# A change to a kernel

A Trainium2 kernel in raw Bass. Each change is traced through the code before it is run; then its result is given, and at the end why.

## The inputs

From the reference program:

~~~python
D_MODEL = 1024
BATCH = 1
SEQ = 256
DEPTH = 2
N_MIXERS = 2
N_A = (DEPTH + 1) // 2
N_B = DEPTH // 2
LRU_WIDTH = D_MODEL
N_LRU_BLOCKS = 4
LRU_BLOCK = LRU_WIDTH // N_LRU_BLOCKS
CONV_WIDTH = 4
LRU_C = 8.0
A_MIN = 0.9
A_MAX = 0.999
HEAD_DIM = 64
N_HEADS = D_MODEL // HEAD_DIM
Q_BLOCK = 128
D_FF = int(math.ceil(8 * D_MODEL / 3 / 256)) * 256
RMS_EPS = 1e-6
DEPTH_2 = 1
MOBA_HEADS = 8
MOBA_HEAD_DIM = 64
MOBA_BLOCK = 256
MOBA_TOPK = 3
MOBA_Q_CHUNK = 64
DIFF_HEADS = 4
DIFF_HEAD_DIM = 64
ATTN_Q_BLOCK = 128
ROPE_THETA = 10000.0
N_GROUPS = 4
EXPERTS_PER_GROUP = 8
N_EXPERTS = N_GROUPS * EXPERTS_PER_GROUP
EXPERT_TOPK = 2
D_EXPERT = 512
NORM_EPS = 1e-6
NEG_INF = -1e30
MOBA_WIDTH = MOBA_HEADS * MOBA_HEAD_DIM
DIFF_QK_WIDTH = DIFF_HEADS * 2 * DIFF_HEAD_DIM
DIFF_V_WIDTH = DIFF_HEADS * 2 * DIFF_HEAD_DIM
_SEGMENTS = (MOBA_WIDTH, MOBA_WIDTH, MOBA_WIDTH, DIFF_QK_WIDTH, DIFF_QK_WIDTH, DIFF_V_WIDTH, D_MODEL, D_MODEL)
IN_WIDTH = sum(_SEGMENTS)
def setup_inputs(seed=0):
    out = dict(first_inputs(seed))
    for name, value in second_inputs(seed + 1).items():
        if name != "x":
            out[name + "_2"] = value
    return out
def setup_inputs(seed=0):
    import zlib
    import numpy as np
    out = dict(_drawn_inputs(seed))
    spreads = {}
    factors = {'lru_gate_b': 8.0,
     'b_ada_2': 3.224,
     'norm1_g_2': 8.0,
     'lambda_q1_2': 8.0,
     'lambda_k1_2': 8.0,
     'lambda_k2_2': 8.0,
     'diff_subln_g_2': 8.0,
     'norm2_g_2': 5.242,
     'b_group_2': 7.684,
     'b_expert_2': 8.0,
     'final_g_2': 2.949}
    for name, (base, spread) in spreads.items():
        noise = np.random.default_rng([zlib.crc32(name.encode()), seed]).standard_normal(out[name].shape)
        drawn = base * np.exp(spread * noise) if base else spread * noise
        out[name] = jnp.asarray(drawn.astype(out[name].dtype))
    for name, factor in factors.items():
        out[name] = (out[name] * factor).astype(out[name].dtype)
    return out
~~~

## The kernel

This version passes the check below. Parts that the changes do not touch are left out, as marked.

~~~python
from contextlib import ExitStack
import numpy as np
import concourse.bass as bass
from concourse import mybir
F32 = mybir.dt.float32
F32R = mybir.dt.float32r
BF16 = mybir.dt.bfloat16
I32 = mybir.dt.int32
ALU = mybir.AluOpType
ACT = mybir.ActivationFunctionType
AX_X = mybir.AxisListType.X
P = 128
SEQ = 256
D = 1024
KC = D // P
TC = SEQ // P
D_FF = 2816
FFN_COLS = 256
FFN_STEPS = D_FF // FFN_COLS
HEADS = 16
HD = 64
N_EXP, N_GRP, GRP = 32, 4, 8
D_EXP = 512
EC = D_EXP // P
SLOTS = 2 * SEQ
SC = SLOTS // P
WIN = 64
SLOT_PAD = SLOTS + WIN
EPS = 1e-6
SCALE = HD ** -0.5
NEG = -1e30
LAM_INIT = 0.2
HALF = KC // 2
C_ID, C_AFTER, C_BEFORE, C_ONES, C_ROT, C_STICK, C_NEG = 0, 128, 256, 384, 512, 640, 1024
# ... lines 35 to 37 left out
N_ROUTE = N_GRP + N_EXP
R_MIX, R_FFN, R_BIN, R_CW, R_CB, R_GB, R_LAM, R_BOUT, R_FIN1, N_ROWS_A = 0, 16, 32, 48, 80, 88, 104, 112, 120, 128
R_N1, R_N2, R_FIN, R_ADA, R_SUB, N_ROWS_B = 0, 8, 16, 24, 72, 73
UNITS = (["rec0", "rec1", "gates", "gb0", "gb1", "lo0", "lo1"] + [f"ffn0_{i}" for i in range(FFN_STEPS)]
         + ["q0", "q1", "k0", "k1", "v0", "v1", "wo0", "wo1"] + [f"ffn1_{i}" for i in range(FFN_STEPS)]
         + ["qm", "km", "vm", "qd", "kd", "vd", "gm0", "gm1", "gd0", "gd1", "pm", "pd", "out0", "out1"])
RING = [n for n in UNITS if not n.startswith("ffn")]
PLACES = 3
UNIT = 4096
FFN_UNIT = 6144
MATRIX = 4096
EXPERT = 3 * MATRIX
EXPERT_SLOTS = 3
LAST_PARTS = 4
SUM_BANK = (7, 0, 0, 0, 0, 0, 0, 4)
EXP_LN_TABLE = 6
PART_PAIRS = ((0, 0), (1, 0), (0, 1))
TILES = ([f"rec{i}" for i in range(4)] + [f"gate{n}_{g}" for n in range(2) for g in range(2)] + ["gb0"]
# ... lines 56 to 59 left out
         + [f"ym{i}" for i in range(4)] + [f"yd{i}" for i in range(4)])
TILE_NO = {n: i for i, n in enumerate(TILES)}
SUMMED = [n for n in UNITS if n[:2] in ("lo", "wo") or n[:3] in ("ffn", "out")]
LAST_TILE = {"rec0": "rec1", "rec1": "rec3", "gb0": "gb1", "gb1": "gb3", "gates": "gate3_1", "q0": "q1", "q1": "q3", "k0": "k1",
             "k1": "k3", "v0": "v1", "v1": "v3", "qm": "qm1", "km": "km1", "vm": "vm1", "qd": "qd1", "kd": "kd1", "vd": "vd1",
# ... lines 65 to 70 stand in the diff
    return SUMMED.index(name) + 1
ADA_UNITS = 12
ADA_GROUP = 4
ADA_EARLY = 10
def program(nc, a, mod_dram, out):
    with ExitStack() as ctx:
        def sb(name, shape, dt=F32):
# ... lines 78 to 84 stand in the diff
        ring_a = wbuf[:, 6 * MATRIX:9 * MATRIX]
        xT = sb("xT", [P, KC, SEQ])
        with nc.sbuf_tensor("big_parts", [P, 2048 + 9728], F32R) as big_parts:
            pass
        with nc.sbuf_tensor("big_half", [P, 2 * (2048 + 9728)], BF16) as big_half:
# ... lines 90 to 93 left out
        with nc.sbuf_tensor("rstd_half", [P, 2 * SEQ], BF16) as count_half:
# ... lines 95 to 98 left out
        small = sb("small", [P, 400])
# ... lines 100 to 104 left out
        ps = ctx.enter_context(nc.psum_tensor("ps", [P, 8, 512], F32))
        ident = cst[:, C_ID:C_ID + P]
        after = cst[:, C_AFTER:C_AFTER + P]
        before = cst[:, C_BEFORE:C_BEFORE + P]
        ones = cst[:, C_ONES:C_ONES + P]
# ... lines 110 to 115 left out
        def flat(lo, n):
            return big[:, lo:lo + n]
        def fm(lo, k=KC):
            return flat(lo, k * SEQ).rearrange("p (k t) -> p k t", k=k)
        hT = fm(0)
        WORK = 2048
# ... lines 122 to 138 left out
        qm, km = fm(WORK, 4), fm(WORK + 1024, 4)
        vm = flat(WORK + 2048, 1024).rearrange("p (c f) -> p c f", c=TC)
        gd = fm(WORK + 1024)
        qd, kd = fm(WORK + 3072, 4), fm(WORK + 4096, 4)
        vd = flat(WORK + 5120, 1024).rearrange("p (c f) -> p c f", c=TC)
        gm = fm(WORK + 6144)
# ... lines 145 to 170 left out
        hidT = flat(4608, 2 * P).rearrange("p (j s) -> p j s", j=2)
        yE = [flat(512 * q, 512) for q in range(2)]
        comb = [flat(1024 + 256 * q, SEQ) for q in range(2)]
        comb_t = [flat(1536 + 256 * q, SEQ) for q in range(2)]
        row_slot, row_slot_t = flat(4864, SEQ // WIN * N_EXP), flat(1536, SEQ // WIN * N_EXP)
# ... lines 176 to 181 stand in the diff
            return cols[:, i:i + 1]
# ... lines 183 to 192 left out
        tile_done = sem("tile_done")
# ... lines 194 to 197 left out
        h_part, h_ready = sem("h_part"), sem("h_ready")
# ... lines 199 to 204 left out
        fh_hi, fh_lo, fg_hi, fg_lo, fu_hi, fu_lo, fd_hi, fd_lo = (
            sem(n) for n in ("fh_hi", "fh_lo", "fg_hi", "fg_lo", "fu_hi", "fu_lo", "fd_hi", "fd_lo"))
# ... lines 207 to 209 left out
        mod_ready = sem("mod_ready")
# ... lines 211 to 218 stand in the diff
        part_done, part_ev, row_sq, half_ms, row_rstd, logit_read, zero_ready, h2_hi, h2_lo = (
# ... lines 220 to 225 left out
        gu_loaded = [sem(f"gu_loaded{i}") for i in range(EXPERT_SLOTS)]
        d_loaded = [sem(f"d_loaded{i}") for i in range(EXPERT_SLOTS)]
        def steps(name):
            return [sem(f"{name}_first"), sem(f"{name}_more")]
# ... lines 230 to 235 stand in the diff
            sem(n) for n in ("y2_done", "fin_add", "fin_sq", "fin_half", "fin_rstd", "fin_ev", "stored"))
        def unit_view(name):
            at = RING.index(name) % PLACES * UNIT
            v = ring_a[:, at:at + UNIT]
            if name == "gates":
                return v.rearrange("p (g n c d) -> p g n c d", g=2, n=4, c=2)
# ... lines 242 to 247 stand in the diff
                    v[:, 4096:6144].rearrange("p (k f) -> p k f", k=2))
        def ffn_part(i, k):
            return [parts[:, (2 * i + q) * 2048:(2 * i + q + 1) * 2048].rearrange("p (k f) -> p k f", k=k) for q in range(2)]
# ... lines 251 to 280 left out
        def wait_unit(eng, name):
            s, n = load_count[name]
            eng.wait_ge(a_loaded[s], 16 * n)
        def wait_used(eng, name):
            if name in SUMMED:
                eng.wait_ge(unit_summed, summed_by(name))
            elif name in GATE_UNITS:
                eng.wait_ge(gate_done, 2 * GATE_UNITS.index(name) + 2)
            else:
                eng.wait_ge(tile_done, TILE_NO[LAST_TILE[name]] + 1)
        def wait_tile(eng, name):
            eng.wait_ge(tile_done, TILE_NO[name] + 1)
# ... lines 293 to 303 left out
        def window(start, w):
            at = nc.s_assert_within(start + w * WIN, 0, SLOTS, skip_runtime_bounds_check_because="w * WIN is less than the expert's slots, which end by SLOTS, or w is 0")
# ... lines 306 to 311 left out
        def load_gate_up(eng, s, e):
            for m, w in enumerate(("w_gate_2", "w_up_2")):
                eng.dma_start(gu_place[s][:, m], a[w][0, bass.ds(e, 1)].rearrange("e (p k) f -> p (e k) f", k=KC)).then_inc(gu_loaded[s], 16)
        def load_down(eng, s, e):
            eng.dma_start(d_place[s], a["w_down_2"][0, bass.ds(e, 1)].rearrange("e p k f -> p (e k) f")).then_inc(d_loaded[s], 16)
        block = ctx.enter_context(nc.Block())
        @block.sync
        def _(sp):
            sp.dma_start(xT[:], a["x"].rearrange("p (k t) -> p k t", k=KC)).then_inc(x_in, 16)
            def load_unit(name):
                n = RING.index(name)
                if n >= PLACES:
                    wait_used(sp, RING[n - PLACES])
# ... lines 325 to 333 left out
            def load_ffn(layer, i, slot, free=None):
                g, u, dn = ffn_views(slot)
                if free is not None:
                    sp.wait_ge(fu_lo, free)
# ... lines 338 to 368 left out
            for name in ("km", "vm"):
# ... lines 370 to 385 stand in the diff
                sp.wait_ge(down_done[0], e + 1)
                load_down(sp, s, e + EXPERT_SLOTS)
# ... lines 388 to 398 left out
            for j in range(LAST_PARTS):
                ks = slice(j * KC // LAST_PARTS, (j + 1) * KC // LAST_PARTS)
                for m, w in enumerate(("w_gate_2", "w_up_2")):
                    sp.dma_start(gu_place[s][:, m, ks], a[w][0, e].rearrange("(p k) f -> p k f", k=KC)[:, ks]).then_inc(last_loaded[j], 16)
            sp.wait_ge(down_done[0], e + 1 - EXPERT_SLOTS)
# ... lines 404 to 412 left out
        def _(pool):
            wait_used(pool, f"ffn0_{FFN_STEPS - 1}")
# ... lines 415 to 420 left out
            for v, at in enumerate((gain[:, 1], ada[:, 24:32], ada[:, 40:48])):
                pool.dma_start(mod_dram[v].rearrange("(k p) -> p k", p=P), at, allow_slow_non_contiguous=True).then_inc(mod_stored, 16)
# ... lines 423 to 428 left out
            for i, q in enumerate((0, 2, 1, 3)):
                pool.wait_ge(h2_hi, i + 1)
                nc.gpsimd.tensor_tensor(turned_at(h2_part[1], q), turned_at(h2tok, q), turned_at(h2_part[0], q).bitcast(F32), ALU.subtract).then_inc(h2_lo, 1)
# ... lines 432 to 450 left out
        def _(act):
            n_chain = [0]
            def link(ins):
                n_chain[0] += 1
                ins.then_inc(act_ch, 1)
                act.wait_ge(act_ch, n_chain[0])
# ... lines 457 to 483 left out
            nc.scalar.activation(small[:, 272:280], small[:, 272:280], ACT.Ln, bias=1.0).then_inc(sp8_ready, 1)
            def split_g(slot, loads):
                act.wait_ge(fi_loaded[slot], 32 * loads)
                nc.scalar.activation(fg_part[0], ffn_views(slot)[0], ACT.Copy).then_inc(fg_hi, 1)
            def split_u(slot):
                nc.scalar.activation(fu_part[0], ffn_views(slot)[1], ACT.Copy).then_inc(fu_hi, 1)
            def first_split(layer):
                if layer:
                    act.wait_ge(unit_summed, summed_by(f"ffn{layer - 1}_{FFN_STEPS - 1}"))
# ... lines 493 to 524 left out
            for hf in range(2):
                act.wait_ge(tanh_kept, hf + 1)
                half = tb[:, HALF * hf:HALF * hf + HALF]
                nc.scalar.activation(half, half, ACT.Sqrt).then_inc(mult_done, 1)
            def ffn_norm(n, layer):
                norm_square(n)
                norm_root(n)
# ... lines 532 to 537 stand in the diff
                def step(s, n, loads, next_loads, before=True):
                    if next_loads is not None:
                        act.wait_ge(ffn_g, n + 1)
                        split_g(1 - s, next_loads)
                    else:
# ... lines 543 to 551 stand in the diff
                    if before:
                        act.wait_ge(unit_summed, n - base + summed - 1)
                    nc.scalar.activation(fd_part[0], ffn_views(s)[2], ACT.Copy).then_inc(fd_hi, 1)
                if layer:
# ... lines 556 to 579 left out
            def soft(c):
# ... lines 581 to 585 left out
                nc.scalar.activation(sk[c % 4], sk[c % 4], ACT.Ln, bias=1.0).then_inc(soft_done, 1)
            def weights(c):
                act.wait_ge(suf_done, c + 1)
                nc.scalar.activation(sk[c % 4], z_banks(c), ACT.Exp).then_inc(w_done, 1)
# ... lines 590 to 598 left out
            norm_square(4)
            norm_root(4)
# ... lines 601 to 614 stand in the diff
            copy_pair("vd1", vd[:, 1])
            act.wait_ge(mod_ready, 4)
            nc.scalar.activation(small[:, 300:302], small[:, 298:300], ACT.Exp).then_inc(mod_ready, 1)
# ... lines 618 to 623 left out
            def pt_copy(u):
                act.wait_ge(t_done, u + 1)
                if u >= 2:
                    act.wait_ge(av_done, pair_of(u - 2) + 1)
# ... lines 628 to 640 stand in the diff
                    pt_copy(2 * c + 1)
# ... lines 642 to 644 left out
                    av_copy(c - 1)
# ... lines 646 to 654 stand in the diff
                c, hf = q // 2, q % 2
# ... lines 656 to 662 left out
            nc.scalar.activation(small[:, 294:296], small[:, 294:296], ACT.Exp, scale=-0.5).then_inc(row_rstd, 1)
            act.wait_ge(row_rstd, 1)
            for i, q in enumerate(order):
                rows, scale = ps[:, q, :].rearrange("t (p k) -> t p k", k=KC), small[:, 294 + q // 2:295 + q // 2]
                nc.scalar.activation(turned_at(h2tok, q), rows, ACT.Identity, scale=scale)
                nc.scalar.activation(turned_at(h2_part[0], q), rows, ACT.Identity, scale=scale).then_inc(h2_hi, 1)
            for c in range(TC):
                act.wait_ge(gmax_done, 1)
                ins = nc.scalar.activation(small[:, 100 + 4 * c:104 + 4 * c], small[:, 36 * c:36 * c + 4], ACT.Exp,
                                           bias=small[:, 96 + c:97 + c], accum_out=small[:, 110 + c:111 + c])
            ins.then_inc(gexp_done, 1)
            for q in range(4):
                nc.scalar.activation(x_tok[:, q // 2, (q % 2) * 512:(q % 2 + 1) * 512], ps[:, q, :], ACT.Copy).then_inc(rows_kept, 1)
            act.wait_ge(m2_ready, 1)
            nc.scalar.activation(small[:, 114:116], small[:, 112:114], ACT.Exp).then_inc(e2_done, 1)
            act.wait_ge(mod_turned, 16)
            for k in range(KC):
                act.wait_ge(gather_pe, k + 1)
                nc.scalar.activation(xs[:, k, 0:SLOTS], ps[:, k % 4, :], ACT.Identity, scale=turned_mod[:, k:k + 1],
                                     bias=turned_mod[:, KC + k:KC + k + 1]).then_inc(gather_ev, 1)
            act.wait_ge(spread_pe, 1)
            nc.scalar.activation(slot_bc, ps[:, 0, :], ACT.Identity, bias=1.0).then_inc(spread_ev, 1)
            act.wait_ge(spread_pe, 2)
            nc.scalar.activation(weight_bc, ps[:, 1, :], ACT.Copy).then_inc(spread_ev, 1)
            act.wait_ge(info_ready, 1)
            def act_window(q, count):
                act.wait_ge(gu_done[q], count + (1 if q else 1 + EXPERT_SLOTS))
# ... lines 690 to 708 left out
        def _(dve):
            n_chain = [0]
            def link(ins):
                n_chain[0] += 1
                ins.then_inc(dve_ch, 1)
                dve.wait_ge(dve_ch, n_chain[0])
# ... lines 715 to 742 left out
            def subtract(lo, whole, hi, hi_sem, count, done):
                dve.wait_ge(hi_sem, count)
                nc.vector.tensor_tensor(lo, whole, hi.bitcast(F32), ALU.subtract).then_inc(done, 1)
# ... lines 746 to 815 left out
            def ffn_norm(n, layer, gains):
# ... lines 817 to 820 left out
                nc.vector.nop().then_inc(h_ready, KC)
# ... lines 822 to 827 left out
            def add_residual(last):
                wait_used(dve, last)
# ... lines 830 to 835 stand in the diff
                    if following:
# ... lines 837 to 842 stand in the diff
                    nc.vector.tensor_copy(hid_part[s][0], hid[:, s]).then_inc(ffn_hid_hi, 1)
                    subtract(hid_part[s][1], hid[:, s], hid_part[s][0], ffn_hid_hi, n + 1, ffn_hid_lo)
# ... lines 845 to 850 stand in the diff
                    step(0, 2 * j + base + 2)
                step(1, base + FFN_STEPS - 2)
                step(0, base + FFN_STEPS - 1, following=False)
            ffn_norm(1, 0, lambda k: col(R_FFN + k))
# ... lines 855 to 857 left out
            def ada_product(u, j):
                w, at = ada_place[u % 2][:, j], ADA_GROUP * u + j
# ... lines 860 to 870 left out
            def soft_plus(c):
                dve.wait_ge(soft_done, c + 1)
                nc.vector.scalar_tensor_tensor(out=sk[c % 4], in0=z_banks(c), scalar=0.0, in1=sk[c % 4], op0=ALU.max, op1=ALU.add).then_inc(sp_done, 1)
            def o_copy(c):
                dve.wait_ge(o_done, c + 1)
                nc.vector.tensor_copy(hT[:, c], ps[:, 4 + c % 2, 0:256]).then_inc(o_evac, 1)
# ... lines 877 to 891 left out
            nc.vector.scalar_tensor_tensor(out=gain[:, 1], in0=ada[:, 32:40], scalar=1.0, in1=cols[:, N_ROWS_A + R_N2:N_ROWS_A + R_N2 + 8],
                                           op0=ALU.add, op1=ALU.mult).then_inc(mod_ready, 2)
# ... lines 894 to 896 left out
            for i in range(2):
                link(nc.vector.tensor_tensor(small[:, 2 * i * HD:(2 * i + 1) * HD], small[:, 2 * i * HD:(2 * i + 1) * HD],
                                             small[:, (2 * i + 1) * HD:(2 * i + 2) * HD], ALU.mult))
# ... lines 900 to 909 stand in the diff
                    wait_tile(dve, f"rot{r}")
# ... lines 911 to 914 left out
                    wait_evac(dve, f"rot{r}")
# ... lines 916 to 921 stand in the diff
            def masked_max(s):
# ... lines 923 to 939 left out
            def norm_diff(u):
# ... lines 941 to 946 left out
                for q, (lo, hi) in enumerate(((0, 128), (128, 384))):
# ... lines 948 to 953 stand in the diff
                if c < 4:
                    norm_head(2 * c)
# ... lines 956 to 969 stand in the diff
            nc.vector.reduce_sum(shift_w, route_t.rearrange("p k n -> p n k"), AX_X)
            nc.vector.tensor_tensor(w_route, w_route, gain[:, 1].unsqueeze(2).to_broadcast([P, KC, WIN]), ALU.mult).then_inc(route_sum, 1)
            for i in range(4):
                wait_tile(dve, f"ym{i}")
# ... lines 974 to 981 stand in the diff
                wait_evac(dve, f"ym{i}")
                g2 = gd[:, 2 * i:2 * i + 2]
# ... lines 984 to 989 stand in the diff
                                                         scalar=ada[:, at + k:at + k + 1], in1=xT[:, k], op0=ALU.mult, op1=ALU.add)
                    if k % 2 == 1:
                        ins.then_inc(x_ready, 1)
            wait_used(dve, "out1")
# ... lines 994 to 1009 left out
            V.tensor_scalar(sm(292, 2), sm(288, 4).rearrange("p (c h) -> p h c", c=TC)[:, 0], 1.0 / D, EPS, ALU.mult, ALU.add).then_inc(half_ms, 1)
            dve.wait_ge(part_done, 1)
            V.tensor_copy(part_logits, ps[:, 4, 0:SEQ]).then_inc(part_ev, 1)
# ... lines 1013 to 1110 left out
            def add_rows(c, hf):
                at = x_tok[:, c, hf * 512:(hf + 1) * 512]
                V.tensor_tensor(at, ps[:, 4 + 2 * c + hf, :], at, ALU.add).then_inc(fin_add, 1)
            def half_mean(c):
                dve.wait_ge(fin_sq, 2 * c + 1)
                V.tensor_scalar(small[:, 292 + c:293 + c], small[:, 288 + 2 * c:289 + 2 * c], 1.0 / D, EPS, ALU.mult, ALU.add).then_inc(fin_half, 1)
# ... lines 1117 to 1125 left out
            for c in range(TC):
                dve.wait_ge(fin_rstd, c + 1)
                dve.wait_ge(fin_add, 2 * TC)
                for hf in range(2):
                    at = (slice(None), c, slice(hf * 512, (hf + 1) * 512))
                    V.scalar_tensor_tensor(out=otok[at], in0=x_tok[at], scalar=small[:, 294 + c:295 + c], in1=final_row[:, hf], op0=ALU.mult, op1=ALU.mult).then_inc(fin_ev, 1)
        @block.tensor
        def _(pe):
            mm = nc.tensor.matmul
# ... lines 1135 to 1140 left out
            def start_tile(name):
                t = TILE_NO[name]
                if t >= 4:
                    pe.wait_ge(evac[t % 4], t // 4)
                return bank(name)
            def wait_rows(i, k):
                pe.wait_ge(h_ready, KC * i + k + 1)
            def product_pair(name, w, m, kn, rhs, norm=None):
                b = start_tile(name)
                for d in range(2):
                    for k in range(kn):
                        if norm is not None and d == 0:
# ... lines 1153 to 1158 stand in the diff
                    ins = mm(b, x[:, k, c * P:(c + 1) * P], w[:, k], start=(k == 0), stop=(k == KC - 1))
                ins.then_inc(tile_done, 1)
            def accumulate(w, kn, k_first, rhs, first, last):
                for k in range(kn):
                    r = rhs(k_first + k)
                    for f in range(KC):
                        ins = mm(ps[:, 4 + f // 2, (f % 2) * 256:(f % 2 + 1) * 256], w[:, k, f * P:(f + 1) * P], r,
                                 start=(first and k == 0 and f % 2 == 0), stop=(last and k == kn - 1), skip_group_check=True)
                return ins
# ... lines 1168 to 1171 left out
            def gates(hf):
                pe.wait_ge(conv_done, hf + 1)
                w = unit_view("gates")
                for n in range(2 * hf, 2 * hf + 2):
                    for g in range(2):
# ... lines 1177 to 1180 left out
                        ins.then_inc(tile_done, 1)
# ... lines 1182 to 1194 left out
            for u in range(2):
                wait_unit(pe, f"lo{u}")
# ... lines 1197 to 1200 left out
            def ffn(layer):
                base = layer * FFN_STEPS
                def half(w, b, wait_rows):
                    for d in range(2):
                        for k in range(KC):
                            if wait_rows and d == 0:
                                pe.wait_ge(fh_lo, KC * layer + k + 1)
# ... lines 1208 to 1285 left out
            for u in range(2):
                wait_unit(pe, f"wo{u}")
                for k in range(4):
                    pe.wait_ge(o_evac, KC if k == 0 and u == 0 else 4 * u + k + 1)
                    ins = accumulate(unit_view(f"wo{u}")[:, k:k + 1], 1, 4 * u + k, lambda k: hT[:, k], u == 0 and k == 0, u == 1 and k == 3)
                ins.then_inc(unit_summed, 1)
            norm_sums(3)
            ffn(1)
# ... lines 1294 to 1306 stand in the diff
                    b = start_tile(f"rot{r + d}")
                    for kk in range(2):
                        ins = mm(b[:, kk * 256:(kk + 1) * 256], rot, x[:, 2 * d + kk], start=True, stop=True)
# ... lines 1310 to 1315 stand in the diff
            second_product("vm", 0)
            rotate("km", km, 2)
            second_product("vm", 1)
# ... lines 1319 to 1326 left out
            def pair_scores(c):
# ... lines 1328 to 1333 left out
                for h in range(2):
                    rows = slice(h * HD, (h + 1) * HD)
                    mm(ps[:, 4 + h, 128:384], q[rows, c4, P:], k[rows, c4, :], start=True, stop=True).then_inc(s_done, 1)
# ... lines 1337 to 1355 left out
                ins.then_inc(t_done, 1)
# ... lines 1357 to 1362 stand in the diff
                    for lo, kb in ((0, 0), (128, 1)):
                        for h in range(2):
                            ins = mm(b[h * HD:(h + 1) * HD, lo:256], vm[:, kb, (2 * c + h) * HD:(2 * c + h + 1) * HD], ptb[h][:, 256 * kb:256 + 128 * kb],
# ... lines 1366 to 1376 left out
            for c in range(PAIRS):
# ... lines 1378 to 1385 left out
                if c:
# ... lines 1387 to 1411 stand in the diff
                for h in range(2):
                    ins = mm(ps[h * WIN:(h + 1) * WIN, 4, 0:SEQ], w_route[:, 2 * b + h], xT[:, 2 * b + h], start=(b == 0), stop=(b == 3))
# ... lines 1414 to 1430 left out
            at, m0, m1 = ps[:, 0, :], mask_half[:, 0:N_EXP], mask_half[:, N_EXP:]
# ... lines 1432 to 1434 left out
            mm(at[:, 64:96], ones_half, m1, start=False, stop=True, skip_group_check=True).then_inc(pos_done, 1)
# ... lines 1436 to 1451 left out
            for q in range(2):
                pe.wait_ge(gather_ev, 5 + q)
                mm(ps[:, q, :], ones, spread[:, q], start=True, stop=True).then_inc(spread_pe, 1)
# ... lines 1455 to 1465 left out
            def pe_window(q, count, s, loads, between):
# ... lines 1467 to 1470 left out
                for k in range(KC):
                    if loads is None and k * LAST_PARTS % KC == 0:
                        pe.wait_ge(last_loaded[k * LAST_PARTS // KC], 32)
                    for h in range(2):
                        at = ps[h * WIN:(h + 1) * WIN, 0, :].rearrange("p (m f) -> p m f", m=2)
# ... lines 1476 to 1569 left out
~~~

## The check

Each version is built for the chip and then run in the instruction-level simulator with its race detector on. The run must end, and the outputs must be finite and agree with the reference within bounds. A version can fail by a data race, a semaphore race, a deadlock, NaN or inf, wrong values, a read of memory that it has not written, or a refusal by the build. The simulator fills memory that was never written with NaN and refuses most reads of bytes that still belong to an earlier tile.

## Change 1, to the kernel above

~~~diff
--- before.py
+++ after.py
@@ -65,6 +65,8 @@
              "pm": "ym3", "pd": "yd3"}
 GATE_UNITS = ["gm0", "gm1", "gd0", "gd1"]
 PAIRS = 8
+PAIR_HALVES = {4: ("pm", 0), 5: ("pm", 1), 7: ("pd", 0)}
+SPLIT = ["km", "vm", "qd", "kd", "vd", "pm", "pd", "out0", "out1"]
 def pair_of(u):
     return u // 2 if u < PAIRS else u - PAIRS // 2
 def summed_by(name):
@@ -78,7 +80,9 @@
             return ctx.enter_context(nc.sbuf_tensor(name, shape, dt))
         def sem(name):
             return ctx.enter_context(nc.semaphore(name))
-        with nc.sbuf_tensor("parts", [P, 3 * MATRIX], F32R) as parts:
+        with (nc.sbuf_tensor("parts", [P, EXPERT], F32R) as parts, nc.sbuf_tensor("parts_f", [P, EXPERT], F32R) as parts_f,
+              nc.sbuf_tensor("parts_0", [P, UNIT], F32R) as parts_0, nc.sbuf_tensor("parts_1", [P, UNIT], F32R) as parts_1,
+              nc.sbuf_tensor("parts_2", [P, UNIT], F32R) as parts_2):
             pass
         wbuf = sb("wbuf", [P, EXPERT_SLOTS * EXPERT])
         ring_f = wbuf[:, 3 * MATRIX:6 * MATRIX]
@@ -176,6 +180,12 @@
         otok = flat(2048, 2048).rearrange("p (c f) -> p c f", c=TC)
         h2tok_square = flat(5120, 2048).rearrange("p (i f) -> p i f", i=4)
         w_route, route_t = (flat(TMP + 512 * i, KC * WIN).rearrange("p (k n) -> p k n", k=KC) for i in range(2))
+        HI_AT = (FFN_UNIT, 0)
+        X_AT = (MATRIX, FFN_UNIT + MATRIX)
+        x_part = [parts_f[:, at:at + KC * SEQ].rearrange("p (k t) -> p k t", k=KC) for at in X_AT]
+        merged_part = x_part
+        qm_part = [region.rearrange("p (k t) -> p k t", k=4) for region in (big_parts[:, WORK:WORK + 1024], parts[:, 2 * MATRIX:2 * MATRIX + 1024])]
+        qd_part = [parts[:, at:at + 1024].rearrange("p (k t) -> p k t", k=4) for at in (2 * MATRIX + 1024, 2 * MATRIX + 2048)]
         eps_col = small[:, 396:397]
         def col(row, table=0):
             i = row + (N_ROWS_A if table else 0)
@@ -211,8 +221,8 @@
         roped = sem("roped")
         s_done, s_max, p_exp, p_norm, t_done, pt_evac, av_done, av_evac = (
             sem(n) for n in ("s_done", "s_max", "p_exp", "p_norm", "t_done", "pt_evac", "av_done", "av_evac"))
-        osq_done, osum_done, oms_done, oroot_done, on_ready = (
-            sem(n) for n in ("osq_done", "osum_done", "oms_done", "oroot_done", "on_ready"))
+        osq_done, osum_done, oroot_done, on_ready = (
+            sem(n) for n in ("osq_done", "osum_done", "oroot_done", "on_ready"))
         gate_done, gate_ev = sem("gate_done"), sem("gate_ev")
         merged_ready = sem("merged_ready")
         mod_stored, mod_turned, route_sum, route_shift = (sem(n) for n in ("mod_stored", "mod_turned", "route_sum", "route_shift"))
@@ -230,6 +240,7 @@
         xw_ready, gu_done, silu_done, hid_done, hidT_pe, hidT_ev, down_done, y_ev, comb_ready = (
             steps(n) for n in ("xw_ready", "gu_done", "silu_done", "hid_done", "hidT_pe", "hidT_ev", "down_done", "y_ev", "comb_ready"))
         more_done = sem("more_done")
+        w_hi, w_lo, in_hi, in_lo = (sem(n) for n in ("w_hi", "w_lo", "in_hi", "in_lo"))
         rows_end, rows_kept, gate_in, final_in = (sem(n) for n in ("rows_end", "rows_kept", "gate_in", "final_in"))
         last_loaded = [sem(f"last_loaded{j}") for j in range(LAST_PARTS)]
         y2_done, fin_add, fin_sq, fin_half, fin_rstd, fin_ev, stored = (
@@ -242,6 +253,13 @@
             if name[:2] in ("lo", "wo", "pm", "pd") or name[:3] == "out":
                 return v.rearrange("p (k f) -> p k f", k=4)
             return v.rearrange("p (k f) -> p k f", k=KC)
+        def unit_parts(name):
+            k = 4 if name[0] in "po" else KC
+            hi, lo = HI_AT[SPLIT.index(name) % 2], (parts_0, parts_1, parts_2)[RING.index(name) % PLACES]
+            return [region.rearrange("p (k f) -> p k f", k=k) for region in (parts_f[:, hi:hi + UNIT], lo)]
+        def halves(v):
+            n = v.shape[1] // 2
+            return [v[:, i * n:(i + 1) * n] for i in range(2)]
         def ffn_views(slot):
             v = ring_f[:, slot * FFN_UNIT:(slot + 1) * FFN_UNIT]
             return (v[:, 0:2048].rearrange("p (k f) -> p k f", k=KC), v[:, 2048:4096].rearrange("p (k f) -> p k f", k=KC),
@@ -370,16 +388,17 @@
                 load_unit(name)
             load_ffn_rest(1)
             wait_used(sp, f"ffn1_{FFN_STEPS - 1}")
-            for e in range(2):
-                load_gate_up(sp, e, e)
-                load_down(sp, e, e)
+            load_gate_up(sp, 0, 0)
             sp.wait_ge(h_ready, 4 * KC)
             sp.dma_start(rope, a["rope"]).then_inc(rope_in, 16)
             for name in RING[RING.index("qd"):]:
                 load_unit(name)
+            wait_used(sp, "pd")
+            load_down(sp, 0, 0)
             wait_used(sp, "out1")
-            load_gate_up(sp, 2, 2)
-            load_down(sp, 2, 2)
+            for e in range(1, EXPERT_SLOTS):
+                load_gate_up(sp, e, e)
+                load_down(sp, e, e)
             def load_next(e, s):
                 sp.wait_ge(gu_done[0], e + 1 + EXPERT_SLOTS)
                 load_gate_up(sp, s, e + EXPERT_SLOTS)
@@ -532,6 +551,18 @@
                 for k in range(KC):
                     act.wait_ge(h_part, KC * layer + k + 1)
                     nc.scalar.activation(h_part_of[0][:, k], hT[:, k], ACT.Copy).then_inc(fh_hi, 1)
+            def hi_half(name, i):
+                n = SPLIT.index(name)
+                if i == 0:
+                    wait_unit(act, name)
+                    if n < 2:
+                        act.wait_ge(fu_lo, 2 * FFN_STEPS - 1 + n)
+                    else:
+                        wait_used(act, SPLIT[n - 2])
+                nc.scalar.activation(halves(unit_parts(name)[0])[i], halves(unit_view(name))[i], ACT.Copy).then_inc(w_hi, 1)
+            def hi_unit(name):
+                hi_half(name, 0)
+                hi_half(name, 1)
             def ffn(layer):
                 base = layer * FFN_STEPS
                 summed = summed_by(f"ffn{layer}_0")
@@ -543,9 +574,13 @@
                         act.wait_ge(ffn_g, n + 1)
                         act.wait_ge(fo_loaded[s], 16 * loads)
                         nc.scalar.activation(fd_part_last[0], ffn_views(s)[2], ACT.Copy).then_inc(fd_hi, 1)
+                        if layer:
+                            hi_unit("km")
                     act.wait_ge(ffn_gu, n + 1)
                     nc.scalar.activation(hid[:, s], ps[:, 2 * s, :], ACT.Silu).then_inc(ffn_silu, 1)
                     if next_loads is None:
+                        if layer:
+                            hi_unit("vm")
                         return
                     split_u(1 - s)
                     act.wait_ge(fo_loaded[s], 16 * loads)
@@ -601,14 +636,20 @@
             norm_square(5)
             norm_root(5)
             norm_shift(5, 0)
+            act.wait_ge(h_ready, 5 * KC)
+            for b in range(4):
+                nc.scalar.activation(x_part[0][:, 2 * b:2 * b + 2], hT[:, 2 * b:2 * b + 2], ACT.Copy).then_inc(fh_hi, 1)
             copy_pair("qm0", qm[:, 0:2])
             copy_pair("qm1", qm[:, 2:4])
             copy_pair("km0", km[:, 0:2])
             copy_pair("km1", km[:, 2:4])
+            hi_unit("qd")
             copy_pair("vm0", vm[:, 0])
             copy_pair("vm1", vm[:, 1])
+            hi_unit("kd")
             copy_pair("qd0", qd[:, 0:2])
             copy_pair("qd1", qd[:, 2:4])
+            hi_unit("vd")
             copy_pair("kd0", kd[:, 0:2])
             copy_pair("kd1", kd[:, 2:4])
             copy_pair("vd0", vd[:, 0])
@@ -628,13 +669,15 @@
                 nc.scalar.activation(ptb[u % 2], ps[:, 2 + u % 2, 0:384], ACT.Copy).then_inc(pt_evac, 1)
             def av_copy(c):
                 act.wait_ge(av_done, c + 1)
-                nc.scalar.activation((qm if c < 4 else qd)[:, c % 4], ps[:, 6 + c % 2, 0:256], ACT.Copy).then_inc(av_evac, 1)
+                nc.scalar.activation((qm_part[0] if c < 4 else qd)[:, c % 4], ps[:, 6 + c % 2, 0:256], ACT.Copy).then_inc(av_evac, 1)
             def gate(c):
                 act.wait_ge(gate_done, c + 1)
                 nc.scalar.activation((gm if c < 4 else gd)[:, 2 * (c % 4):2 * (c % 4) + 2], ps[:, c % 2, :], ACT.Sigmoid).then_inc(gate_ev, 1)
             for c in range(PAIRS):
                 expo(2 * c)
                 expo(2 * c + 1)
+                if c in PAIR_HALVES:
+                    hi_half(*PAIR_HALVES[c])
                 gate(c)
                 if c < 4:
                     pt_copy(2 * c)
@@ -646,9 +689,20 @@
             av_copy(PAIRS - 1)
             act.wait_ge(av_evac, 8)
             nc.scalar.activation(fm(0, 4), qd, ACT.Square).then_inc(osq_done, 1)
-            act.wait_ge(oms_done, 1)
-            nc.scalar.activation(fm(0, 4), fm(0, 4), ACT.Sqrt).then_inc(oroot_done, 1)
             act.add_instruction(mybir.InstLoadActFuncSet(name=nc.get_next_instruction_name(), act_func_set_id=EXP_LN_TABLE, ins=[], outs=[]))
+            hi_half("pd", 1)
+            act.wait_ge(osum_done, 1)
+            sums = fm(0, 4).rearrange("p k t -> p (k t)")
+            link(nc.scalar.activation(sums, ps[:, 4:6, :].rearrange("p b n -> p (b n)"), ACT.Ln, scale=1.0 / P, bias=eps_col))
+            nc.scalar.activation(sums, sums, ACT.Exp, scale=-0.5).then_inc(oroot_done, 1)
+            for i in range(2):
+                act.wait_ge(on_ready, i + 1)
+                nc.scalar.activation(qd_part[0][:, 2 * i:2 * i + 2], qd[:, 2 * i:2 * i + 2], ACT.Copy).then_inc(in_hi, 1)
+            hi_unit("out0")
+            for i in range(4):
+                act.wait_ge(merged_ready, i + 1)
+                nc.scalar.activation(merged_part[0][:, 2 * i:2 * i + 2], gm[:, 2 * i:2 * i + 2], ACT.Copy).then_inc(in_hi, 1)
+            hi_unit("out1")
             order = (0, 2, 1, 3)
             for i, q in enumerate(order):
                 act.wait_ge(htok_pe, i + 1)
@@ -830,6 +884,12 @@
                 for b in range(4):
                     ins = nc.vector.tensor_tensor(xT[:, 2 * b:2 * b + 2], ps[:, 4 + b, :].rearrange("p (k t) -> p k t", k=2), xT[:, 2 * b:2 * b + 2], ALU.add)
                     ins.then_inc(x_ready, 1)
+            def lo_half(name, i):
+                hi, lo = (halves(v)[i] for v in unit_parts(name))
+                subtract(lo, halves(unit_view(name))[i], hi, w_hi, 2 * SPLIT.index(name) + i + 1, w_lo)
+            def lo_unit(name):
+                lo_half(name, 0)
+                lo_half(name, 1)
             def ffn(layer):
                 base = layer * FFN_STEPS
                 def step(s, n, following=True):
@@ -837,6 +897,8 @@
                         split_g(1 - s, n + 1)
                     else:
                         subtract(fd_part_last[1], ffn_views(s)[2], fd_part_last[0], fd_hi, n + 1, fd_lo)
+                        if layer:
+                            lo_unit("km")
                     dve.wait_ge(ffn_silu, n + 1)
                     nc.vector.tensor_tensor(hid[:, s], hid[:, s], ps[:, 2 * s + 1, :], ALU.mult).then_inc(ffn_hid, 1)
                     dve.wait_ge(ffn_hid, n + 1)
@@ -845,6 +907,8 @@
                     if following:
                         split_u(1 - s, n + 1)
                         subtract(fd_part[1], ffn_views(s)[2], fd_part[0], fd_hi, n + 1, fd_lo)
+                    elif layer:
+                        lo_unit("vm")
                 step(0, base)
                 with dve.Fori(0, (FFN_STEPS - 3) // 2) as j:
                     step(1, 2 * j + base + 1)
@@ -900,10 +964,14 @@
                 ins = nc.vector.reduce_sum(small[:, 298 + i:299 + i], small[:, 2 * i * HD:(2 * i + 1) * HD], AX_X)
                 ins.then_inc(mod_ready, 1)
             norm_scale(5, lambda k: gain[:, 0, k:k + 1])
+            for b in range(4):
+                subtract(x_part[1][:, 2 * b:2 * b + 2], hT[:, 2 * b:2 * b + 2], x_part[0][:, 2 * b:2 * b + 2], fh_hi, 2 * KC + b + 1, fh_lo)
             dve.wait_ge(rope_in, 16)
             for i, x in enumerate((qm, km, qd, kd)):
                 for d in range(2):
                     r = 2 * i + d
+                    if d == 0 and i in (1, 2):
+                        lo_unit(("qd", "vd")[i - 1])
                     xx = x[:, 2 * d:2 * d + 2]
                     t3 = rope_t.rearrange("p (k t) -> p k t", k=2)
                     u3 = rope_u.rearrange("p (k t) -> p k t", k=2)
@@ -916,6 +984,8 @@
                     ins = nc.vector.tensor_tensor(xx, t3, u3, ALU.add)
                     ins.then_inc(roped, 1)
                     dve.wait_ge(roped, r + 1)
+                if i == 1:
+                    lo_unit("kd")
             dve.wait_ge(mod_ready, 5)
             link(nc.vector.tensor_tensor(small[:, 302:303], small[:, 300:301], small[:, 301:302], ALU.subtract))
             link(nc.vector.tensor_scalar(small[:, 302:303], small[:, 302:303], LAM_INIT, None, ALU.add))
@@ -948,6 +1018,10 @@
                     ins = nc.vector.scalar_tensor_tensor(out=pbuf[0][:, lo:hi], in0=pbuf[0][:, lo:hi], scalar=small[:, 314 + q:315 + q],
                                                          in1=pbuf[1][:, lo:hi], op0=ALU.mult, op1=ALU.subtract)
                 ins.then_inc(p_norm, 1)
+            def av_low(c):
+                dve.wait_ge(av_evac, c + 1)
+                nc.vector.tensor_tensor(qm_part[1][:, c], ps[:, 6 + c % 2, 0:256], qm_part[0][:, c].bitcast(F32), ALU.subtract).then_inc(in_lo, 1)
+            link(nc.vector.tensor_scalar(small[:, 303:304], col(R_SUB, 1), 1.0 - LAM_INIT, None, ALU.mult))
             for c in range(PAIRS):
                 masked_max(2 * c)
                 masked_max(2 * c + 1)
@@ -956,14 +1030,19 @@
                     norm_head(2 * c + 1)
                 else:
                     norm_diff(c + 4)
-            dve.wait_ge(osum_done, 1)
-            link(nc.vector.tensor_scalar(flat(0, 1024), ps[:, 4:6, :].rearrange("p b n -> p (b n)"), 1.0 / P, EPS, ALU.mult, ALU.add))
-            nc.vector.nop().then_inc(oms_done, 1)
+                if c in PAIR_HALVES:
+                    lo_half(*PAIR_HALVES[c])
+                if 2 <= c < 6:
+                    av_low(c - 2)
+            lo_half("pd", 0)
             dve.wait_ge(oroot_done, 1)
-            link(nc.vector.reciprocal(flat(0, 1024), flat(0, 1024)))
-            link(nc.vector.tensor_scalar(small[:, 303:304], col(R_SUB, 1), 1.0 - LAM_INIT, None, ALU.mult))
-            nc.vector.scalar_tensor_tensor(out=flat(WORK + 3072, 1024), in0=flat(WORK + 3072, 1024), scalar=small[:, 303:304], in1=flat(0, 1024),
-                                           op0=ALU.mult, op1=ALU.mult).then_inc(on_ready, 1)
+            for i in range(2):
+                ks = slice(2 * i, 2 * i + 2)
+                nc.vector.scalar_tensor_tensor(out=qd[:, ks], in0=qd[:, ks], scalar=small[:, 303:304], in1=fm(0, 4)[:, ks], op0=ALU.mult, op1=ALU.mult).then_inc(on_ready, 1)
+            for i in range(2):
+                ks = slice(2 * i, 2 * i + 2)
+                subtract(qd_part[1][:, ks], qd[:, ks], qd_part[0][:, ks], in_hi, i + 1, in_lo)
+            lo_half("pd", 1)
             dve.wait_ge(route_in, 16)
             shift_w = small[:, 160:160 + WIN]
             link(nc.vector.tensor_tensor(route_t, w_route, ada[:, 24:32].unsqueeze(2).to_broadcast([P, KC, WIN]), ALU.mult))
@@ -974,8 +1053,12 @@
                 dve.wait_ge(gate_ev, i + 1)
                 g2 = gm[:, 2 * i:2 * i + 2]
                 nc.vector.tensor_tensor(g2, bank(f"ym{i}").rearrange("p (k t) -> p k t", k=2), g2, ALU.mult).then_inc(evac_sem(f"ym{i}"), 1)
+            lo_half("out0", 0)
+            lo_half("out0", 1)
             dve.wait_ge(route_shift, 1)
             nc.vector.tensor_tensor(bias36[:], bias36[:], ps[:, 7, 0:N_ROUTE], ALU.add)
+            def merged_low(i):
+                subtract(merged_part[1][:, 2 * i:2 * i + 2], gm[:, 2 * i:2 * i + 2], merged_part[0][:, 2 * i:2 * i + 2], in_hi, 2 + i + 1, in_lo)
             for i in range(4):
                 wait_tile(dve, f"yd{i}")
                 dve.wait_ge(gate_ev, 4 + i + 1)
@@ -984,6 +1067,11 @@
                 nc.vector.tensor_tensor(g2, bank(f"yd{i}").rearrange("p (k t) -> p k t", k=2), g2, ALU.mult).then_inc(evac_sem(f"yd{i}"), 1)
                 wait_evac(dve, f"yd{i}")
                 nc.vector.tensor_tensor(gm[:, 2 * i:2 * i + 2], gm[:, 2 * i:2 * i + 2], g2, ALU.add).then_inc(merged_ready, 1)
+                if i:
+                    merged_low(i - 1)
+            merged_low(3)
+            lo_half("out1", 0)
+            lo_half("out1", 1)
             def gated_residual(at, bank0):
                 for k in range(KC):
                     ins = nc.vector.scalar_tensor_tensor(out=xT[:, k], in0=ps[:, bank0 + k // 2, (k % 2) * 256:(k % 2 + 1) * 256],
@@ -1153,6 +1241,20 @@
                             wait_rows(norm, k)
                         ins = mm(b[:, d * 256:(d + 1) * 256], w[:, k, (m + d) * P:(m + d + 1) * P], rhs[:, k], start=(k == 0), stop=(k == kn - 1))
                 ins.then_inc(tile_done, 1)
+            def product_pair_parts(name, w, m, kn, rhs):
+                b = start_tile(name)
+                for d in range(2):
+                    for k in range(kn):
+                        for i, (px, pw) in enumerate(PART_PAIRS):
+                            ins = mm(b[:, d * 256:(d + 1) * 256], w[pw][:, k, (m + d) * P:(m + d + 1) * P], rhs[px][:, k],
+                                     start=(k == 0 and i == 0), stop=(k == kn - 1 and i == 2))
+                ins.then_inc(tile_done, 1)
+            def token_major_parts(name, w, x, c):
+                b = start_tile(name)
+                for k in range(KC):
+                    for i, (px, pw) in enumerate(PART_PAIRS):
+                        ins = mm(b, x[px][:, k, c * P:(c + 1) * P], w[pw][:, k], start=(k == 0 and i == 0), stop=(k == KC - 1 and i == 2))
+                ins.then_inc(tile_done, 1)
             def token_major(name, w, x, c):
                 b = start_tile(name)
                 for k in range(KC):
@@ -1294,13 +1396,20 @@
             pe.wait_ge(const_in, 32)
             norm_sums(4)
             norm_sums(5)
+            def wait_parts(name):
+                pe.wait_ge(w_lo, 2 * SPLIT.index(name) + 2)
             def second_product(nm, h):
+                if nm == "qm":
+                    if h == 0:
+                        wait_unit(pe, nm)
+                    product_pair(f"{nm}{h}", unit_view(nm), 2 * h, KC, hT, 4 if h == 0 else None)
+                    return
                 if h == 0:
-                    wait_unit(pe, nm)
+                    wait_parts(nm)
                 if nm[0] == "v":
-                    token_major(f"{nm}{h}", unit_view(nm), hT, h)
+                    token_major_parts(f"{nm}{h}", unit_parts(nm), x_part, h)
                 else:
-                    product_pair(f"{nm}{h}", unit_view(nm), 2 * h, KC, hT, 4 if (nm, h) == ("qm", 0) else None)
+                    product_pair_parts(f"{nm}{h}", unit_parts(nm), 2 * h, KC, x_part)
             def rotate(nm, x, r):
                 for d in range(2):
                     wait_evac(pe, f"{nm}{d}")
@@ -1310,6 +1419,7 @@
                     ins.then_inc(tile_done, 1)
             for h in range(2):
                 second_product("qm", h)
+            pe.wait_ge(fh_lo, 2 * KC + 4)
             second_product("km", 0)
             rotate("qm", qm, 0)
             second_product("km", 1)
@@ -1357,6 +1467,7 @@
             def pair_values(c):
                 if c >= 2:
                     pe.wait_ge(av_evac, c - 1)
+                    pe.wait_ge(in_lo, min(c - 1, 4))
                 b = ps[:, 6 + c % 2]
                 if c < 4:
                     pe.wait_ge(pt_evac, 2 * c + 2)
@@ -1387,25 +1498,28 @@
                     pair_values(c - 1)
             pair_values(PAIRS - 1)
             pe.wait_ge(gate_ev, PAIRS)
-            wait_unit(pe, "pm")
+            wait_parts("pm")
             pe.wait_ge(av_evac, 4)
-            product_pair("ym0", unit_view("pm"), 0, 4, qm)
+            pe.wait_ge(in_lo, 4)
+            product_pair_parts("ym0", unit_parts("pm"), 0, 4, qm_part)
             pe.wait_ge(osq_done, 1)
             for i in range(4):
                 ins = mm(ps[:, 4 + i // 2, (i % 2) * 256:(i % 2 + 1) * 256], ones, fm(0, 4)[:, i], start=True, stop=True)
             ins.then_inc(osum_done, 1)
             for i in range(1, 4):
-                product_pair(f"ym{i}", unit_view("pm"), 2 * i, 4, qm)
-            pe.wait_ge(route_sum, 1)
-            mm(ps[:, 7, 0:N_ROUTE], ones, small[:, 160:160 + N_ROUTE], start=True, stop=True).then_inc(route_shift, 1)
-            pe.wait_ge(on_ready, 1)
-            wait_unit(pe, "pd")
+                product_pair_parts(f"ym{i}", unit_parts("pm"), 2 * i, 4, qm_part)
+            wait_parts("pd")
+            pe.wait_ge(in_lo, 4 + 2)
             for i in range(4):
-                product_pair(f"yd{i}", unit_view("pd"), 2 * i, 4, qd)
+                if i == 2:
+                    pe.wait_ge(route_sum, 1)
+                    mm(ps[:, 7, 0:N_ROUTE], ones, small[:, 160:160 + N_ROUTE], start=True, stop=True).then_inc(route_shift, 1)
+                product_pair_parts(f"yd{i}", unit_parts("pd"), 2 * i, 4, qd_part)
             for u in range(2):
-                wait_unit(pe, f"out{u}")
-                pe.wait_ge(merged_ready, 2 * u + 2)
-                ins = accumulate(unit_view(f"out{u}"), 4, 4 * u, lambda k: gm[:, k], u == 0, u == 1)
+                wait_parts(f"out{u}")
+                pe.wait_ge(in_lo, 6 + 2 * u + 2)
+                for i, (px, pw) in enumerate(PART_PAIRS):
+                    ins = accumulate(unit_parts(f"out{u}")[pw], 4, 4 * u, lambda k: merged_part[px][:, k], u == 0 and i == 0, u == 1 and i == 2)
                 ins.then_inc(unit_summed, 1)
             for b in range(4):
                 pe.wait_ge(x_ready, 4 * 5 + b + 1)
~~~

### Trace

1. The hunks in order:
 - `PAIR_HALVES = {4: ("pm", 0), 5: ("pm", 1), 7: ("pd", 0)}` and the nine-name list `SPLIT`.
 - Alias tensors `parts`, `parts_f`, `parts_0..2` under `wbuf`.
 - `HI_AT`, `X_AT`, `x_part`, `merged_part`, `qm_part`, `qd_part`.
 - `oms_done` dropped; `w_hi`, `w_lo`, `in_hi`, `in_lo` added.
 - `unit_parts`, `halves`.
 - SP: expert loads moved later.
 - ACT: `hi_half`/`hi_unit` in the FFN tail, projections, pair loop and tail; root by Ln/Exp.
 - DVE: `lo_half`/`lo_unit`, `av_low`, `merged_low`, split output norm.
 - PE: `product_pair_parts`, `token_major_parts`, `wait_parts`, new waits, three-term output product.

2. Addresses in words. EXPERT = 12288, `wbuf` = 36864. `parts` covers 0..12288, `parts_f` 12288..24576 (exactly `ring_f`), and `parts_0..2` the three places of `ring_a`. Each unit's low part therefore lies on the unit itself, and `lo_half` computes whole − hi in place. Inside `parts_f`, the high parts are 6144..10240 and 0..4096, and `x_part` is 4096..6144 and 10240..12288. These are disjoint and end at 12288. `qm_part[1]` and `qd_part` fill `parts` 8192..11264, beyond expert 0's 8192 gate/up words if those come first; the lines placing them are left out.

3. Does the early `hi_unit("km")` overwrite FFN weights still in use? It writes slot 1's gate and up words after `fu_lo >= 21`, the low split of global step 20, which sits in slot 1. `vm` writes slot 0 after `fu_lo >= 22`, step 21. Down weights start at word 4096 of a slot and are untouched by either. Both `km` and `vm` load before `load_ffn_rest(1)`. Closed by `act.wait_ge(fu_lo, 2 * FFN_STEPS - 1 + n)`.

4. Are the `x_part` counts right? FFN splits leave `fh_hi` at 2·8 = 16; the four copies give 17..20, and DVE waits for `2 * KC + b + 1`. PE waits for `fh_lo` 20 before `km0`. The copies follow `h_ready` 40, the same top count that `product_pair` with norm 4 needs. The counts agree.

5. Can the projections deadlock? ACT's `qd` high part needs `km1` finished; of the weight splits `km1` needs only `w_lo` 2, given in the FFN tail. DVE's `lo_unit("qd")` comes after rot0 and rot1 are evacuated, so rot2 and rot3 get their banks. `lo_unit("kd")` needs ACT past `vm1`, whose weights were split earlier. `lo_unit("vd")` needs ACT past `qd1`, whose low part was finished before rot2. No cycle shows; the later PE order is partly left out.

6. Expert loads: down 0 waits for `pd` to be used, which follows all reads of `qm_part` and `qd_part`. Experts 1 and 2 wait for `out1`, which follows PE's reads of `parts_f` and of the ring. Closed for PE's reads by `wait_used(sp, "out1")`.

7. `av_low(c)` reads bank 6 + c % 2 after `av_evac` c+1. PE reuses that bank for pair c+2 only after `in_lo` c+1, by `min(c - 1, 4)`. At c = 2 the wait is 1; at c = 5 it is 4; at c = 7 it stays 4. DVE issues `av_low(0)` at its trip 2 and `av_low(3)` at trip 5, one trip ahead of each need. No bank conflict is found.

8. Now the DVE order of low halves, by `w_lo`. `km`, `vm`, `qd`, `kd`, `vd` give 1..10. In the pair loop, `if c in PAIR_HALVES: lo_half(*PAIR_HALVES[c])` runs at c = 4 (`pm`,0 → 11), c = 5 (`pm`,1 → 12) and c = 7 (`pd`,0 → 13). Directly after the loop stands `lo_half("pd", 0)`. Is this the first split of that half? No: 7 is a key of `PAIR_HALVES`, so it is the second. It increments `w_lo` to 14, and `lo_half("pd", 1)` gives 15. ACT, by contrast, splits `pd` half 0 once, at c = 7, and half 1 once after the loop.

9. Effect on data: `subtract(lo, halves(unit_view(name))[i], hi, ...)` reads the unit at the place that it writes. The first pass leaves whole − hi; the second leaves whole − 2·hi, about −hi. For k = 0, 1 the `yd` sum becomes nearly x·hi − x·hi, so half of the differential branch almost cancels. This is finite and wrong on every schedule.

10. Effect on counts: every later `w_lo` is one too high. The sequence is `out0` 16 and 17, `out1` 18 and 19. `wait_parts` asks 2·index + 2: `pd` 14, `out0` 16, `out1` 18. Each wait is met with the unit's second half not yet split.

11. Does anything else order each read?
 - `pd`: `yd0` reuses `ym0`'s bank, whose evacuation DVE issues after `lo_half("pd", 1)`. DVE is strict FIFO by the Trainium skill's page on PSUM, and linked instructions with waits lie between. A cover is plausible.
 - `out0`: PE also waits for `in_lo` 8, incremented by `merged_low(1)` after both `out0` halves. Covered in the same way.
 - `out1`: PE waits for `in_lo` 10, the increment of `merged_low(3)`, which DVE issues before `lo_half("out1", 0)`. The other wait, `w_lo` 18, is met by half 0. Half 1 increments to 19, which nothing on PE awaits.

12. Following `out1`: with pw = 1, `accumulate` reads `unit_parts("out1")[1]` at k = 0..3; k = 2, 3 are half 1. DVE's `lo_half("out1", 1)` writes those same words of place 28 % 3 = 1. Between PE's last wait and the read there are only matmuls, 64 for the first two pairs. Time may separate the accesses, but no semaphore does. This is an unordered write and read of SBUF.

13. The remaining places, briefly. Ln takes `scale=1.0 / P, bias=eps_col`, then Exp with −0.5 gives the inverse root, linked between. `sums` is written after `osum_done`, so after PE's read of the squares. DVE reads it after `oroot_done`. The new product operands are F32R on both sides. ACT and DVE, not GpSimd, read PSUM. `small[:, 303:304]` is computed before the loop with `link`. None of these fails.

14. Weighing: the repeated `lo_half("pd", 0)` brings two faults, the short `out1` wait and the doubled subtraction. The race detector judges ordering while the run is under way, whereas the values are compared at its end; the unordered `out1` access should therefore be reported first. If the detector counted the actual gap in time as order, the wrong values would be the result. The forecast is a data race.

Verdict before the run: it fails with a data race (chance of passing: 3 in 100).

### Result

The version failed with a data race.

~~~text
RaceCondition: Single-core race (core 0)
READ(wbuf) without proper synchronization with prior op WRITE(parts_2) which is DVE instruction #555, but this READ is only synchronized with DVE instructions through #552.
Prior Instruction I-2396 : DVE TensorTensor wait:S[w_hi]>=13 out=[dt.float32r@parts_2_set:[[4096, 128], [1, 2048]]] in=[dt.float32@wbuf_set+32768:[[36864, 128], [1, 2048]], dt.float32@parts_f_set+6144:[[12288, 128], [1, 2048]]] op=AluOpType.subtract  update:S[w_lo]++1
Current Instruction I-2398 : DVE TensorTensor wait:S[w_hi]>=13 out=[dt.float32r@parts_2_set:[[4096, 128], [1, 2048]]] in=[dt.float32@wbuf_set+32768:[[36864, 128], [1, 2048]], dt.float32@parts_f_set+6144:[[12288, 128], [1, 2048]]] op=AluOpType.subtract  update:S[w_lo]++1
~~~

## Trying a fix

Trace step 8 found this fault. Both named instructions subtract into `parts_2` under `w_hi` >= 13: I-2396 is the `PAIR_HALVES` split of `pd` half 0, and I-2398 repeats it in place. A repair must keep one, with `w_lo` ending at 14 for `pd`.

~~~diff
--- before.py
+++ after.py
@@ -1035,5 +1035,4 @@
                 if 2 <= c < 6:
                     av_low(c - 2)
-            lo_half("pd", 0)
             dve.wait_ge(oroot_done, 1)
             for i in range(2):
~~~

With one split left, `pd` ends at `w_lo` 14, `out0` at 16 and `out1` at 18, which `wait_parts` asks for, and no low part is subtracted twice. ACT supplies `w_hi` 13 within trip 7, before its tail waits, so the loop's split cannot stall. The remaining risk is an ordering fault in left-out lines or the tail that the early stop hid; the printed counts and buffer places agree, so a pass is more likely. Chance of passing: 88 in 100.

The patched version passed the check.

The pass confirms that dropping the repeat cures the reported race, and that no ordering fault hidden behind it stops the run; the patched version was not run on a chip. It adds no wait and gives up no part of the change: the split of `pd` half 0 stays in the loop's last trip, and the printed code shows no other half split twice.

## Why change 1 failed

The deciding rule is that a wait on ACT's count orders each DVE split after ACT, but not the two splits after each other. It comes from the message, and the Trainium skill's VectorE page agrees: DRAIN does not make a same-engine read after write safe without a semaphore. Before the change PE read `pd` as loaded, with no in-place split to order.

A chip would be harmed too: by the code's arithmetic the weight's low part is wrong wherever the second call reads what the first wrote.

The trace in hindsight. The forecast was right, and step 8 found the cause. The pair that reported was another one. Step 12 chose PE's read of `out1` against `lo_half("out1", 1)`; step 9 saw the second call read the place the first wrote, but took it for wrong values only and never asked what orders the two. That pair comes earlier than `out1`. Step 9's "wrong on every schedule" is too strong: where the unordered second read is stale, it leaves whole − hi. Step 14 counts two faults where the repeat brings a third, this race. The `w_lo` counts of step 10 stand by the code (14, 16, 18 asked; 15, 17, 19 reached), but that race was not run. In the patched version the counts reach 14, 16, 18. Steps 2 and 5 rested partly on left-out lines; its pass settles those doubts for the simulator.

To carry over. When work is moved into a loop by a table, check that no issue of the same item remains outside; for an in-place split a repeat issues one semaphore increment too many and subtracts twice where it reads the first result, and with neither a wait on the first call's completion nor an explicit drain between the two it is also an unordered same-engine read after write.
